# Double-placing the attention score tiles in PSUM for the context query blocks, and the matching relaxation of the score matmuls' wait

A Trainium2 kernel in raw Bass, reviewed for correctness before it was run.

## The reference

~~~python
import math
import jax, jax.numpy as jnp
from jax import lax
import numpy as np
D_MODEL = 1024
BATCH = 1
SEQ = 512
DEPTH = 2
CTX_LEN = 256
GRID_W = 64
HEAD_DIM = 64
N_HEADS_A = (D_MODEL // 2) // HEAD_DIM
N_KV_A = N_HEADS_A // 4
GQA_GROUP = N_HEADS_A // N_KV_A
WINDOW = 128
BLOCK = 128
BAND = BLOCK + 2 * WINDOW
CONV_CH = D_MODEL // 4
CONV_W = 3
DIFF_DIM = 32
N_HEADS_C = (D_MODEL // 4) // (2 * DIFF_DIM)
N_EXPERTS = 16
EXPERT_FF = D_MODEL
CAPACITY_FACTOR = 2
ROPE_THETA = 10000.0
EPS = 1e-6
NEG_INF = -1e30
A_Q = N_HEADS_A * HEAD_DIM
A_KV = N_KV_A * HEAD_DIM
C_QK = N_HEADS_C * 2 * DIFF_DIM
C_V = N_HEADS_C * 2 * DIFF_DIM
PROJ_SPLITS = (A_Q, A_KV, A_KV, CONV_CH, CONV_CH, CONV_CH, C_QK, C_QK, C_V)
PROJ_DIM = A_Q + 2 * A_KV + 3 * CONV_CH + 2 * C_QK + C_V
MIX_DIM = A_Q + CONV_CH + C_V
kernel_name = 'hybrid_parallel_heads_ec_moe_dit'
def _rmsnorm(x, g):
    xf = x.astype(jnp.float32)
    y = xf * lax.rsqrt(jnp.mean(xf * xf, axis=-1, keepdims=True) + EPS)
    return (y * g.astype(jnp.float32)).astype(x.dtype)
def _split_proj(p):
    outs, start = [], 0
    for w in PROJ_SPLITS:
        outs.append(p[..., start:start + w])
        start += w
    return outs
def _axial_angles(L, n):
    rows = L // GRID_W
    row = jnp.broadcast_to(jnp.arange(rows, dtype=jnp.float32)[:, None], (rows, GRID_W)).reshape(-1)
    col = jnp.broadcast_to(jnp.arange(GRID_W, dtype=jnp.float32)[None, :], (rows, GRID_W)).reshape(-1)
    inv = ROPE_THETA ** (-jnp.arange(0, n, 2, dtype=jnp.float32) / n)
    return row[:, None] * inv[None, :], col[:, None] * inv[None, :]
def _rotate(x, ang):
    shape = (1, ang.shape[0]) + (1,) * (x.ndim - 3) + (ang.shape[1],)
    cos = jnp.cos(ang).reshape(shape).astype(x.dtype)
    sin = jnp.sin(ang).reshape(shape).astype(x.dtype)
    x1, x2 = jnp.split(x, 2, axis=-1)
    return jnp.concatenate([x1 * cos - x2 * sin, x2 * cos + x1 * sin], axis=-1)
def _rope_2d(x):
    L, d = x.shape[1], x.shape[-1]
    ang_r, ang_c = _axial_angles(L, d // 2)
    xr, xc = jnp.split(x, 2, axis=-1)
    return jnp.concatenate([_rotate(xr, ang_r), _rotate(xc, ang_c)], axis=-1)
def _window_gqa(q, k, v, kc, vc, sink):
    B, L, H, dh = q.shape
    Lc = kc.shape[1]
    nblk = L // BLOCK
    qb = jnp.moveaxis((q * dh ** -0.5).reshape(B, nblk, BLOCK, N_KV_A, GQA_GROUP, dh), 1, 0)
    pad = ((0, 0), (WINDOW, WINDOW), (0, 0), (0, 0))
    kp = jnp.pad(k, pad)
    vp = jnp.pad(v, pad)
    sink_l = jnp.broadcast_to(sink.astype(jnp.float32).reshape(1, N_KV_A, GQA_GROUP, 1, 1),
                              (B, N_KV_A, GQA_GROUP, BLOCK, 1))
    def block(args):
        qi, i = args
        start = i * BLOCK
        kb = lax.dynamic_slice_in_dim(kp, start, BAND, axis=1)
        vb = lax.dynamic_slice_in_dim(vp, start, BAND, axis=1)
        qpos = start + jnp.arange(BLOCK)
        kpos = start - WINDOW + jnp.arange(BAND)
        ok = (jnp.abs(qpos[:, None] - kpos[None, :]) <= WINDOW) & (kpos >= 0)[None, :] & (kpos < L)[None, :]
        s_loc = jnp.einsum('bqkgd,bskd->bkgqs', qi, kb).astype(jnp.float32)
        s_loc = jnp.where(ok, s_loc, NEG_INF)
        s_ctx = jnp.einsum('bqkgd,bckd->bkgqc', qi, kc).astype(jnp.float32)
        p = jax.nn.softmax(jnp.concatenate([s_ctx, s_loc, sink_l], axis=-1), axis=-1).astype(v.dtype)
        return (jnp.einsum('bkgqc,bckd->bqkgd', p[..., :Lc], vc)
                + jnp.einsum('bkgqs,bskd->bqkgd', p[..., Lc:Lc + BAND], vb))
    out = lax.map(block, (qb, jnp.arange(nblk)))
    return jnp.moveaxis(out, 0, 1).reshape(B, L, H * dh)
def _ctx_gqa(qc, kc, vc, sink):
    B, Lc, H, dh = qc.shape
    qg = (qc * dh ** -0.5).reshape(B, Lc, N_KV_A, GQA_GROUP, dh)
    s = jnp.einsum('bqkgd,bckd->bkgqc', qg, kc).astype(jnp.float32)
    sink_l = jnp.broadcast_to(sink.astype(jnp.float32).reshape(1, N_KV_A, GQA_GROUP, 1, 1),
                              (B, N_KV_A, GQA_GROUP, Lc, 1))
    p = jax.nn.softmax(jnp.concatenate([s, sink_l], axis=-1), axis=-1)[..., :Lc].astype(vc.dtype)
    return jnp.einsum('bkgqc,bckd->bqkgd', p, vc).reshape(B, Lc, H * dh)
def _short_conv(h, gb, gc, w):
    L = h.shape[1]
    half = CONV_W // 2
    up = jnp.pad(gc * h, ((0, 0), (half, half), (0, 0)))
    y = sum(up[:, j:j + L] * w[j] for j in range(CONV_W))
    return gb * y
def _diff_weights(qi, K, lam):
    d = qi.shape[-1]
    s = jnp.einsum('bqhjd,bkhjd->bhjqk', qi * d ** -0.5, K).astype(jnp.float32)
    p = jax.nn.softmax(s, axis=-1)
    return p[:, :, 0] - lam * p[:, :, 1]
def _diff_attn_latent(q, k, v, kc, vc, lam):
    B, L, H, _, d = q.shape
    K = jnp.concatenate([kc, k], axis=1)
    V = jnp.concatenate([vc, v], axis=1)
    qb = jnp.moveaxis(q.reshape(B, L // BLOCK, BLOCK, H, 2, d), 1, 0)
    def block(qi):
        a = _diff_weights(qi, K, lam).astype(V.dtype)
        return jnp.einsum('bhqk,bkhe->bqhe', a, V)
    out = lax.map(block, qb)
    return jnp.moveaxis(out, 0, 1).reshape(B, L, H, 2 * d)
def _diff_attn_ctx(qc, kc, vc, lam):
    a = _diff_weights(qc, kc, lam).astype(vc.dtype)
    return jnp.einsum('bhqk,bkhe->bqhe', a, vc)
def _mixer(hx, hc, w_in, w_out, sink, conv_w, lam_p, subln, lam_init, need_ctx):
    B, L, _ = hx.shape
    Lc = hc.shape[1]
    qa, ka, va, cin, cb, cc, qd, kd, vd = _split_proj(hx @ w_in)
    qa_c, ka_c, va_c, cin_c, cb_c, cc_c, qd_c, kd_c, vd_c = _split_proj(hc @ w_in)
    ka_c = ka_c.reshape(B, Lc, N_KV_A, HEAD_DIM)
    va_c = va_c.reshape(B, Lc, N_KV_A, HEAD_DIM)
    ya = _window_gqa(_rope_2d(qa.reshape(B, L, N_HEADS_A, HEAD_DIM)),
                     _rope_2d(ka.reshape(B, L, N_KV_A, HEAD_DIM)),
                     va.reshape(B, L, N_KV_A, HEAD_DIM), ka_c, va_c, sink)
    yb = _short_conv(cin, cb, cc, conv_w)
    lp = lam_p.astype(jnp.float32)
    lam = jnp.exp(jnp.sum(lp[0] * lp[1])) - jnp.exp(jnp.sum(lp[2] * lp[3])) + lam_init
    kd_c = kd_c.reshape(B, Lc, N_HEADS_C, 2, DIFF_DIM)
    vd_c = vd_c.reshape(B, Lc, N_HEADS_C, 2 * DIFF_DIM)
    yd = _diff_attn_latent(_rope_2d(qd.reshape(B, L, N_HEADS_C, 2, DIFF_DIM)),
                           _rope_2d(kd.reshape(B, L, N_HEADS_C, 2, DIFF_DIM)),
                           vd.reshape(B, L, N_HEADS_C, 2 * DIFF_DIM), kd_c, vd_c, lam)
    yd = (_rmsnorm(yd, subln) * (1.0 - lam_init)).reshape(B, L, C_V)
    out_x = jnp.concatenate([ya, yb, yd], axis=-1) @ w_out
    if not need_ctx:
        return out_x, None
    yac = _ctx_gqa(qa_c.reshape(B, Lc, N_HEADS_A, HEAD_DIM), ka_c, va_c, sink)
    ybc = _short_conv(cin_c, cb_c, cc_c, conv_w)
    ydc = _diff_attn_ctx(qd_c.reshape(B, Lc, N_HEADS_C, 2, DIFF_DIM), kd_c, vd_c, lam)
    ydc = (_rmsnorm(ydc, subln) * (1.0 - lam_init)).reshape(B, Lc, C_V)
    out_c = jnp.concatenate([yac, ybc, ydc], axis=-1) @ w_out
    return out_x, out_c
def _ec_moe(h, router, w_gate, w_up, w_down):
    B, n, _ = h.shape
    cap = CAPACITY_FACTOR * n // N_EXPERTS
    aff = jax.nn.softmax((h @ router).astype(jnp.float32), axis=-1)
    g, idx = lax.top_k(jnp.swapaxes(aff, 1, 2), cap)
    bidx = jnp.arange(B)[:, None, None]
    xs = h[bidx, idx]
    a = jnp.einsum('becd,edf->becf', xs, w_gate)
    u = jnp.einsum('becd,edf->becf', xs, w_up)
    y = jnp.einsum('becf,efd->becd', jax.nn.silu(a) * u, w_down) * g[..., None].astype(h.dtype)
    return jnp.zeros_like(h).at[bidx, idx].add(y)
def setup_inputs(seed: int = 0) -> dict:
    key = jax.random.key(seed)
    ks = jax.random.split(key, 20)
    D = D_MODEL
    f32 = jnp.float32
    def nrm(k, shape, s):
        return jax.random.normal(k, shape, f32) * s
    return {
        'x': nrm(ks[0], (BATCH, SEQ, D), 1.0),
        'c': nrm(ks[1], (BATCH, D), 1.0),
        'ctx': nrm(ks[2], (BATCH, CTX_LEN, D), 1.0),
        'c_ctx': nrm(ks[3], (D,), 1.0),
        'w_ada': nrm(ks[4], (DEPTH, D, 6 * D), 0.5 * D ** -0.5),
        'b_ada': nrm(ks[5], (DEPTH, 6 * D), 0.02),
        'norm1': 1.0 + nrm(ks[6], (DEPTH, D), 0.02),
        'norm2': 1.0 + nrm(ks[7], (DEPTH, D), 0.02),
        'w_in': nrm(ks[8], (DEPTH, D, PROJ_DIM), D ** -0.5),
        'w_out': nrm(ks[9], (DEPTH, MIX_DIM, D), MIX_DIM ** -0.5),
        'attn_sink': nrm(ks[10], (DEPTH, N_HEADS_A), 0.5),
        'conv_w': nrm(ks[11], (DEPTH, CONV_W, CONV_CH), CONV_W ** -0.5),
        'diff_lambda': nrm(ks[12], (DEPTH, 4, DIFF_DIM), 0.1),
        'diff_subln': 1.0 + nrm(ks[13], (DEPTH, 2 * DIFF_DIM), 0.02),
        'router': nrm(ks[14], (DEPTH, D, N_EXPERTS), D ** -0.5),
        'w_gate': nrm(ks[15], (DEPTH, N_EXPERTS, D, EXPERT_FF), D ** -0.5),
        'w_up': nrm(ks[16], (DEPTH, N_EXPERTS, D, EXPERT_FF), D ** -0.5),
        'w_down': nrm(ks[17], (DEPTH, N_EXPERTS, EXPERT_FF, D), EXPERT_FF ** -0.5),
        'norm_final': 1.0 + nrm(ks[18], (D,), 0.02),
    }
def reference(x, c, ctx, c_ctx, w_ada, b_ada, norm1, norm2, w_in, w_out, attn_sink, conv_w,
              diff_lambda, diff_subln, router, w_gate, w_up, w_down, norm_final):
    silu_c = jax.nn.silu(c)
    silu_cc = jax.nn.silu(c_ctx)
    for l in range(DEPTH):
        need_ctx = l < DEPTH - 1
        mod_x = silu_c @ w_ada[l] + b_ada[l]
        mod_c = silu_cc @ w_ada[l] + b_ada[l]
        sh1, sc1, g1, sh2, sc2, g2 = jnp.split(mod_x[:, None, :], 6, axis=-1)
        csh1, csc1, cg1, csh2, csc2, cg2 = jnp.split(mod_c, 6, axis=-1)
        lam_init = 0.8 - 0.6 * math.exp(-0.3 * l)
        hx = _rmsnorm(x, norm1[l]) * (1.0 + sc1) + sh1
        hc = _rmsnorm(ctx, norm1[l]) * (1.0 + csc1) + csh1
        ox, oc = _mixer(hx, hc, w_in[l], w_out[l], attn_sink[l], conv_w[l], diff_lambda[l],
                        diff_subln[l], lam_init, need_ctx)
        x = x + g1 * ox
        hx2 = _rmsnorm(x, norm2[l]) * (1.0 + sc2) + sh2
        x = x + g2 * _ec_moe(hx2, router[l], w_gate[l], w_up[l], w_down[l])
        if need_ctx:
            ctx = ctx + cg1 * oc
            hc2 = _rmsnorm(ctx, norm2[l]) * (1.0 + csc2) + csh2
            ctx = ctx + cg2 * _ec_moe(hc2, router[l], w_gate[l], w_up[l], w_down[l])
    return _rmsnorm(x, norm_final)
_drawn_inputs = setup_inputs
def setup_inputs(seed=0):
    import zlib
    import numpy as np
    out = dict(_drawn_inputs(seed))
    spreads = {}
    factors = {'norm1': 5.367,
     'norm2': 6.235,
     'attn_sink': 8.0,
     'diff_subln': 190.915,
     'norm_final': 23.819,
     'diff_lambda': 2.739}
    for name, (base, spread) in spreads.items():
        noise = np.random.default_rng([zlib.crc32(name.encode()), seed]).standard_normal(out[name].shape)
        drawn = base * np.exp(spread * noise) if base else spread * noise
        out[name] = __import__('jax').numpy.asarray(drawn.astype(out[name].dtype))
    for name, factor in factors.items():
        out[name] = (out[name] * factor).astype(out[name].dtype)
    return out
~~~

## The kernel before

This version passed the check below.

Parts that the change does not touch are left out, as marked.

~~~python
import math
from contextlib import ExitStack
import numpy as np
import concourse.bass as bass
from concourse import mybir
F32 = mybir.dt.float32
F32R = mybir.dt.float32r
BF16 = mybir.dt.bfloat16
U32 = mybir.dt.uint32
ALU = mybir.AluOpType
ACT = mybir.ActivationFunctionType
AX_X = mybir.AxisListType.X
AX_XY = mybir.AxisListType.XY
P = 128
GRID_W = 64
ROPE_THETA = 10000.0
EPS = 1e-6
MASKED = -1e30
RING = 12
SLOT = 2048
HEAD = 64
DIFF = 32
CAPACITY_FACTOR = 2
CONV_W = 3
SMALL = 174
LAMBDAS = 256
# ... lines 27 to 48 left out
def small_columns(c, c_ctx, norm1, norm2, conv_w, diff_subln, b_ada, attn_sink, diff_lambda):
    rows = [a.reshape(-1, P) for a in (c, c_ctx, norm1, norm2, conv_w, np.tile(diff_subln, (1, 2)), b_ada)]
    flat = [np.broadcast_to(a.reshape(1, -1), (P, a.size)) for a in (attn_sink, diff_lambda)]
    return np.ascontiguousarray(np.concatenate([a.T for a in rows] + flat, 1))
def build_program(nc, x, ctx, w_ada, w_adat, w_ahead, c_rows, w_in, w_out, router, w_gate, w_up, w_down, norm_final, small_in, rope, numbers, out):
    DEPTH, D = w_adat.shape[0], x.shape[2]
    PROJ = 256 * w_in.shape[1]
    GROUPS = 12
    HEAD_GROUPS = w_ada.shape[1]
    SEQ, CTX = x.shape[1], ctx.shape[1]
    NX, NC = SEQ // P, CTX // P
    NB = NX + NC
    T = NB * P
    KD = D // P
    NE = router.shape[3]
    F = w_gate.shape[5]
    KF = F // P
    CAPX, CAPC = CAPACITY_FACTOR * SEQ // NE, CAPACITY_FACTOR * CTX // NE
    CAP = CAPX + CAPC
    HW = D // (2 * HEAD)
    NKV = HW // 4
    PAIRS = HW // 2
    HD = D // (8 * DIFF)
    NG = 2 * HD
    assert (D, F, KD, NX, NC, NE, HW, HD, PROJ) == (1024, 1024, 8, 4, 2, 16, 8, 4, 2304)
    assert (CAPX, CAPC) == (64, 32)
    UNITS_E = 12
    es = ExitStack()
    def sb(name, shape, dt=F32):
        return es.enter_context(nc.sbuf_tensor(name, shape, dt))
    def sem(name):
        return es.enter_context(nc.semaphore(name))
    res = nc.dram_tensor("residual", (T, D), F32, kind="Internal").ap()
    xnd = nc.dram_tensor("normed_rows", (T, D), F32, kind="Internal").ap()
    silu_row = nc.dram_tensor("silu_rows", (2, D), F32, kind="Internal").ap()
# ... lines 84 to 86 left out
    BIG = 7680
# ... lines 88 to 102 left out
    KEY_HALVES = [(0, 1, 4), (2, 3, 5)]
    NPROB = 6
    prob = [area(BIG + 9984 + 769 * n, 769) for n in range(NPROB)]
    PT = [area(BIG + 14598, 6, P), area(BIG + 15366, 6, P)]
    PT += [ring[:, 11, 768 * n:768 * n + 768].rearrange("p (a m) -> p a m", a=6) for n in range(2)]
    dout = ring[:, 10, 0:2 * T].rearrange("p (c m) -> p c m", c=2)
    WK = BIG + 14592
# ... lines 110 to 115 left out
    PADX, PADC = SEQ + 2, CTX + 2
    upad = area(BIG + 16134, 2, PADX + PADC)
    n_x = [area(BIG + at, D) for at in (7424, 8448, 10240)]
    n_n = [area(BIG + 11264 + D * n, D) for n in range(2)]
    n_j = area(BIG + 5376, D)
    AHEAD = 2
# ... lines 122 to 134 left out
    END_BANKS = [(6, 7), (5, 4), (0, 1), (3, 2)]
# ... lines 136 to 141 left out
    AHEAD_SLOTS = 2
    ahead_w = [area(BIG + 10240 + SLOT * n, 2, D) for n in range(AHEAD_SLOTS)]
    ahead_c = area(BIG + 14336, 2, D)
    ahead_p = [area(at, D).bitcast(BF16).rearrange("p (a k) -> p a k", a=2) for at in (BIG + 16640, BIG + 7424)]
    sqd = area(BIG + 8448, 2, T)
    xs = [[area(BIG + 5120 + 8 * CAP * n, 8, CAP) for n in range(2)], [area(MOE1 + 8 * CAPX * n, 8, CAPX) for n in range(2)]]
    hTs = [area(BIG + 5120 + 16 * CAP, 6, P), area(MOE1 + 16 * CAPX, 4, P)]
    LATE = [SLOT * n for n in range(6)]
    EXTRA = [LATE, [BIG + 11536 + SLOT * n for n in range(4)] + LATE[0:4] + [BIG + 9488]]
    EARLY = [0, 4]
# ... lines 152 to 156 left out
    LISTS = 80
# ... lines 158 to 192 left out
    first = sb("first", [P, NE])
    apart = sb("apart", [P, NE])
    token = sb("token", [P, NE])
    spread = sb("spread", [P, 4])
# ... lines 197 to 205 left out
    psum = es.enter_context(nc.psum_tensor("psum", [P, 4096], F32))
# ... lines 207 to 220 left out
    LONG_UNITS, LONG_SLOTS = w_adat.shape[1], 5
    AHEAD_UNITS = w_ahead.shape[1]
    assert 4 * HEAD_GROUPS == 2 * AHEAD_UNITS == 4 * NX
    LONG_CHUNK = 4 * HEAD_GROUPS
    LONG_CHUNKS = 2 * LONG_UNITS
# ... lines 226 to 228 left out
    for l in range(DEPTH):
# ... lines 230 to 235 left out
        turn = RING + len(EXTRA[l])
        plan(("exp", l), [None for m in range(UNITS_E * NE) if m % turn < RING])
    ahead_sum = sem("ahead_sum")
    ahead_landed = [sem(f"ahead_landed{s}") for s in range(AHEAD_SLOTS)]
# ... lines 240 to 248 left out
    TURN = [RING + len(x) for x in EXTRA]
    FIRST_IN_RING = 8
# ... lines 251 to 255 left out
    def long_place(l, m):
        turn, u = divmod(m, TURN[l])
        u = place_in_turn(l, u)
        if u < RING:
            n = where[("exp", l)] + u
            return ring[:, n % RING, :], landed[n % RING], 16 * (n // RING + 1 + turn)
        x = u - RING
        at = EXTRA[l][x]
        if l == 0:
            return arena[:, at:at + SLOT], extra_landed[EARLY[1] + x], 16 * (turn + 1)
        loads = len(range(RING + x - EARLY[1], UNITS_E * NE, TURN[0])) if x >= EARLY[1] else 0
        return arena[:, at:at + SLOT], extra_landed[x], 16 * (turn + 1 + loads)
    spare = [long_place(DEPTH - 1, UNITS_E * (NE - 2) + 9 + n)[0][:, 0:D] for n in range(2)]
    FGAIN_UNIT = UNITS_E * (NE - 2) + 8
    fgain = long_place(DEPTH - 1, FGAIN_UNIT)[0][:, 0:D]
    def spent(n):
        beside = UNITS_E * NE - len(range(where[("exp", 0)], where[("winA", 1)]))
        return n + beside * (n >= where[("winA", 1)])
    def slot(n, k):
# ... lines 275 to 281 left out
    def long_loaded(l, u):
        before = sum(len(range(u % LONG_SLOTS, LONG_UNITS, LONG_SLOTS)) for j in range(l))
        return long_landed[u % LONG_SLOTS], 16 * (before + u // LONG_SLOTS + 1)
    def long_summed(l, units):
        return long_sum, sum(LONG_CHUNKS * long_streams(j) for j in range(l)) + 2 * units * long_streams(l)
    LONG_A = [(0, 0, 4, 4, 5, 8, 8, 8), (0, 2, 2, 3, 3, 3, 4, 4)]
    LONG_D = [(7, 5, 5, 5, 5, 0, 0), (3, 3, 3, 2, 0, 0, 0)]
    for l in range(DEPTH):
        assert sum(LONG_A[l]) + sum(LONG_D[l]) == LONG_CHUNKS * long_streams(l)
    def arrive(e, n):
        e.wait_ge(landed[n % RING], 16 * (n // RING + 1))
    s_const = sem("const_made")
    s_cload = sem("const_loaded")
    s_lamr = sem("lambdas_then_router_loaded")
    s_cs = sem("silu_ready")
    s_row = sem("ada_row")
    s_adaT = sem("ada_transposed")
    s_col = sem("ada_col")
    s_lamx = sem("lambda_sums")
    dch = sem("dve_chain")
    ach = sem("act_chain")
    pch = sem("pool_chain")
    s_norm = [sem("norm_scales1"), sem("norm_scales2")]
    s_lam = sem("lambda_ready")
    s_nf = sem("final_gain_loaded")
    s_num = sem("first_then_all_numbers_loaded")
    f_sum = sem("final_summed")
    last_lat = sem("last_latents_down")
    lat_yg = sem("last_latents_gated")
    ahead_mm = sem("ahead_rows_summed")
    ahead_x = sem("ahead_rows_complete")
    first_in = [sem(f"first_in{j}") for j in range(3)]
    first_tab = sem("first_rope_table")
    lead_in = [sem(f"lead_in{j}") for j in range(3)]
    f_rms = sem("final_rms")
    f_out = sem("final_scaled")
    s_end = sem("out_stored")
    chains = {"d": 0, "a": 0, "p": 0}
    def dlink(e, ins):
        chains["d"] += 1
        ins.then_inc(dch, 1)
        e.wait_ge(dch, chains["d"])
    def alink(e, ins):
        chains["a"] += 1
        ins.then_inc(ach, 1)
        e.wait_ge(ach, chains["a"])
    def plink(e, ins):
        chains["p"] += 1
        ins.then_inc(pch, 1)
        e.wait_ge(pch, chains["p"])
    def nq(l):
        return NB if l < DEPTH - 1 else NX
    class Step:
        pass
    def attention(l):
        steps = []
        for kind in "DW":
            for b in range(nq(l)):
                for n in range(HD):
                    st = Step()
                    st.kind, st.b, st.n, st.i = kind, b, n, len(steps)
                    if b >= NX:
                        st.blocks = list(range(NX, NB))
                    elif kind == "D":
                        st.blocks = [j for half in KEY_HALVES for j in half]
                    else:
                        st.blocks = list(range(NX, NB)) + [j for j in (b - 1, b, b + 1) if 0 <= j < NX]
                    st.keys = P * len(st.blocks)
                    st.width = st.keys + (kind == "W")
                    st.pair = b * 2 + n // 2 if kind == "D" else 2 * nq(l) + b * 4 + n
                    st.closes = kind == "W" or n % 2 == 1
                    st.pt = [st.i % 4] if kind == "D" else [2 * (st.i % 2), 2 * (st.i % 2) + 1]
                    steps.append(st)
        return steps
    def scores_at(st, x):
        return 1024 * x
    def half_keys(st):
        return st.keys // 2
    def scored(st, x):
        s0 = scores_at(st, x)
        if st.kind == "W":
            return psum[:, s0:s0 + st.width]
        return psum[:, s0:s0 + 1024].rearrange("p (h k) -> p h k", h=2)[:, :, 0:half_keys(st)]
    def key_place(t):
        h = int(t in KEY_HALVES[1])
        return h, P * KEY_HALVES[h].index(t)
    def turned_at(st, x):
        return 2048 + x * st.keys
    def values_at(st):
        return 3584
    SQUARES_AT, SQUARE_CHUNKS = 1, 4
    def square_columns(l, c):
        n = nq(l) * P // 2
        return c % 2, slice(c // 2 * n, c // 2 * n + n), n
    def square_chunk(l, st):
        c = st.i - 4 * nq(l) - SQUARES_AT
        return square_columns(l, c) if st.kind == "W" and 0 <= c < SQUARE_CHUNKS else None
    SHIFT_MADE, SHIFT_SPREAD = 2, 3
    def shift_columns(l):
        return NE if l == DEPTH - 1 else 2 * NE
    ATT = [attention(l) for l in range(DEPTH)]
    def conv_plan(l):
        plan = []
        for j in range(6):
            cuts = (0, 3, 6, 8) if l == DEPTH - 1 and j < 4 else (0, 4, 8)
            plan += [(j, "main", range(a, b)) for a, b in zip(cuts, cuts[1:])]
        if l < DEPTH - 1:
            plan += [(j, "ctx", ks) for j in range(6) for ks in (range(4), range(4, 8))]
        return plan
    def conv_piece(l, i):
        plan = conv_plan(l)
        return plan[i] if 0 <= i < len(plan) else (None, None, range(0))
    def ends(ks):
        return len(ks) > 0 and ks[-1] == KD - 1
    def conv_results(l, i):
        return sum(ends(ks) for _, _, ks in conv_plan(l)[:max(i, 0)])
    def reader_before(l, i):
        mine = set(ATT[l][i].pt)
        return max([st.pair + 1 for st in ATT[l][:i] if mine & set(st.pt)], default=0)
    def list_groups(l):
        latents = (0, NX, (0, 32), CAPX)
        return [latents, (NX, NB, (64,), CAPC)] if l < DEPTH - 1 else [latents]
    LISTS_AT = 3840
    def across_at(l, r0):
        if r0 == 64:
            return 5 * 512
        if l == DEPTH - 1:
            return (3 - r0 // 32) * 512
        return (7 - r0 // 32) * 512 + 256
    def signals(l):
        n = nq(l)
        s = dict.fromkeys("xn rt nt hd ha kvc ta ke vdc tb kde".split(), NB)
        s |= dict.fromkeys("pa pb".split(), NB - 1)
        s |= dict.fromkeys("rope ropeb".split(), NX)
        s |= dict.fromkeys("qe qde x1 ort orc oxn ot od oa lp lc lg".split(), n)
        s |= dict.fromkeys("S nm exp".split(), 16 * n)
        s |= dict.fromkeys("rc scaled T c4".split(), 8 * n)
        s |= dict.fromkeys("rl first".split(), 4 * n)
        s |= dict.fromkeys("AV mix".split(), 6 * n)
        s |= dict(dsq=2, dnorm=SQUARE_CHUNKS, dss=SQUARE_CHUNKS, drt=SQUARE_CHUNKS)
        s |= dict(cm=6 if l < DEPTH - 1 else 3, cx=3, ce=conv_results(l, 99))
        s |= dict.fromkeys("li".split(), 1)
        s |= dict.fromkeys("asub aexp aff aT pad rows ri".split(), len(list_groups(l)))
        s |= dict(gl=16, xtl=3, xsl=3) if l < DEPTH - 1 else dict(gl=0, xtl=0, xsl=0)
        s |= dict.fromkeys("xt xm xs gc silu he th hs yg".split(), NE)
        gates = 3 if l < DEPTH - 1 else 2
        both = l < DEPTH - 1
        s |= dict(tab=16 * (l > 0), gx=gates, gxe=gates - 1, g2e=1, po=n - 1, gat=16 * NE, gc=NE)
        s |= dict(sc=16 * NE, sk=16 * NE, yf=NE + 1, gi=3 * (NE - 2), sa=0, ad=0) if both else dict(
            sc=0, sk=0, yf=0, gi=NE - 2, sa=2 * NE + 1, ad=2 * NE)
        s |= {f"nx{j}": 16 * len(range(j + 3, NB, 3)) for j in range(3)}
        s |= {f"{name}{j}": 16 * len(range(j, n, 3)) for j in range(3) for name in ("ox", "stx")}
        if l == DEPTH - 1:
# ... lines 435 to 437 left out
    SIGNALS = [signals(l) for l in range(DEPTH)]
# ... lines 439 to 446 left out
    LS = [Layer(l) for l in range(DEPTH)]
# ... lines 448 to 457 left out
    def lam_init(l):
        return 0.8 - 0.6 * math.exp(-0.3 * l)
    def row_x(l, t):
        return held[t] if l == DEPTH - 1 else o_x[t % 3]
# ... lines 462 to 475 left out
    def conv_done(l, j, part):
        if part == "main":
            if l < DEPTH - 1:
                return LS[l]("cm", j + 1)
            if j % 2 == 0:
                return LS[l]("cm", j // 2 + 1)
        elif j % 2 == 0:
            return LS[l]("cx", j // 2 + 1)
        return free, spent(where[("winC", l, j // 2)]) + 1
# ... lines 485 to 487 left out
    PAIR_LOOPS = (NE - 2) // 2
    def expert_loads(l, e):
        return ([(0, 0)] if e == 0 else []) + [(1, e)] + ([(0, e + 1)] if e < NE - 1 else []) + [(2, e)]
    def unit_no(l, e, m):
        return e * UNITS_E + (spent(where[("exp", l)]) + m)
    def body_experts(eng, written_out=False):
        yield 0, 0
# ... lines 495 to 506 left out
    def _(sp):
# ... lines 508 to 520 left out
        for l in range(DEPTH):
            base = where[("exp", l)]
            while n < base:
                if n == 2:
# ... lines 525 to 561 left out
            def load_long(which, expert, m0):
                for q in range(4):
                    m = m0 + q
                    dst, sem_of, _ = long_place(l, m)
                    if m < TURN[l] and place_in_turn(l, m) < RING:
                        sp.wait_ge(free, spent(base) + place_in_turn(l, m) + 1 - RING)
                    elif m >= TURN[l]:
                        sp.wait_ge(free, spent(base) + m + 1 - TURN[l])
                    if m == RING + EARLY[l]:
# ... lines 571 to 587 left out
            if l < DEPTH - 1:
                n = where[("winA", l + 1)]
        sp.wait_ge(free, spent(where[("exp", DEPTH - 1)]) + FGAIN_UNIT + 1)
        sp.wait_ge(*long_place(DEPTH - 1, UNITS_E * NE - 1)[1:])
        sp.dma_start(fgain, norm_final.rearrange("(a n) -> a n", a=1).broadcast_to([P, D])).then_inc(s_nf, 16)
# ... lines 593 to 597 left out
    def _(pool):
# ... lines 599 to 624 left out
        for l in range(DEPTH):
            L = LS[l]
# ... lines 627 to 649 left out
            for st in ATT[l]:
                if st.kind == "D":
                    pool.wait_ge(*L("rc", st.i + 1))
                    u = 2 * st.i
# ... lines 654 to 785 left out
    def _(act):
# ... lines 787 to 794 left out
        for l in range(DEPTH):
            L = LS[l]
# ... lines 797 to 869 left out
            def exponent(st, x):
# ... lines 871 to 874 left out
                p = prob[u % NPROB][:, 0:st.width]
                if st.kind == "D":
                    p = p.rearrange("p (h k) -> p h k", h=2)
                act.activation(p, scored(st, x), ACT.Exp,
                               bias=smx[:, 0, u % 8:u % 8 + 1], accum_out=smx[:, 1, u % 8:u % 8 + 1]
                               ).then_inc(L["exp"], 1)
            for i in range(len(steps) + 2):
                j, part, ks = conv_piece(l, i - 1)
                if ends(ks) and j < 2:
                    act.wait_ge(*conv_done(l, j, part))
                    at, n = (1, SEQ) if part == "main" else (PADX + 1, CTX)
                    act.activation(upad[:, j, at:at + n], bank(6, n), ACT.Copy).then_inc(L["ce"], 1)
                if i < len(steps):
                    exponent(steps[i], 0)
                    exponent(steps[i], 1)
                if i >= 2:
# ... lines 891 to 894 left out
                    for x, buf in enumerate(st.pt):
                        at, n = turned_at(st, x), len(st.blocks)
                        ins = act.activation(PT[buf][:, 0:n, :],
                                             psum[:, at:at + n * P].rearrange("p (a m) -> p a m", a=n), ACT.Copy)
                    ins.then_inc(L["c4"], 1)
            act.wait_ge(*L("dss", SQUARE_CHUNKS))
# ... lines 901 to 963 left out
    def _(pe):
# ... lines 965 to 967 left out
        def kept_awake(n):
            for _ in range(n):
                mm(bank(6).rearrange("p (a m) -> p a m", a=4), identb[:], identb[:].unsqueeze(1).broadcast_to([P, 4, P]),
                   start=True, stop=True)
        def ada_mm(gi, at=0):
            l, g = ada_order[gi]
            if gi:
                pe.wait_ge(s_row, gi)
            for h in range(2):
                n = where[("ada", l, g)] + h
                arrive(pe, n)
                for j in range(4):
                    ins = mm(psum[32 * j:32 * j + 32, at:at + 512], cs[:, 4 * h + j, :], slot(n, 4)[:, j, :], start=h == 0,
                             stop=h == 1)
                ins.then_inc(free, 1)
# ... lines 983 to 1004 left out
        for l in range(DEPTH):
            L = LS[l]
            last = l == DEPTH - 1
            for i in range(NB + 2):
# ... lines 1009 to 1016 left out
                if 1 <= i <= NB:
# ... lines 1018 to 1023 left out
                    for j in range(3):
                        if last and t >= NX and j < 2:
                            continue
                        if t == 0:
                            arrive(pe, where[("winA", l)] + j)
                        dst = bank(2 + t % 2, 256, 256 * j) if j < 2 else bank(4 + t % 2, 256)
                        for k in range(KD):
                            ins = mm(dst, hT[:, k, toks(t)], slot(where[("winA", l)] + j, 8)[:, k, :], start=k == 0,
                                     stop=k == KD - 1)
                        if t == (NX if last and j < 2 else NB) - 1:
                            ins.then_inc(free, 1)
                        elif j == 2:
                            ins.then_inc(L["pa"], 1)
                        if t == 0 and j == 0:
                            turn_block(l, 1)
                if i >= 2:
                    t = i - 2
                    if t < NX:
                        pe.wait_ge(*L("rope", t + 1))
                    else:
                        pe.wait_ge(*L("kvc", t + 1))
                    if t >= 1:
                        if not (last and t >= NX):
                            pe.wait_ge(*L("ke", t))
                        elif t > NX:
                            pe.wait_ge(*L("ke", t - 1))
                        pe.wait_ge(*L("qe", min(t, nq(l))))
                    if t < nq(l):
                        for a in range(4):
                            tr(bank(6, P, a * P), rq[t % 2][:, a * P:(a + 1) * P], ident[:])
                    kbank = keys_bank(l, t)
                    tr(bank(kbank, P), rk[t % 2][:, 0:P], ident[:])
                    tr(bank(kbank, P, P), rk[t % 2][:, P:2 * P], ident[:]).then_inc(L["ta"], 1)
            for i in range(NB + 1):
                if i < NB:
                    t = i
                    if t < 2:
                        pe.wait_ge(*L("kvc", NB - 1 + t))
                    else:
                        pe.wait_ge(*L("vdc", t - 1))
                        pe.wait_ge(*L("ropeb", min(t - 1, NX)))
                    for j in range(3):
                        if last and t >= NX and j < 1:
                            continue
                        if t == 0:
                            arrive(pe, where[("winD", l)] + j)
                        dst = bank(2 + t % 2, 256, 256 * j) if j < 2 else bank(4 + t % 2, 256)
                        for k in range(KD):
                            ins = mm(dst, hT[:, k, toks(t)], slot(where[("winD", l)] + j, 8)[:, k, :], start=k == 0,
                                     stop=k == KD - 1)
                        if t == (NX if last and j < 1 else NB) - 1:
                            ins.then_inc(free, 1)
                        elif j == 2:
                            ins.then_inc(L["pb"], 1)
                if i >= 1:
                    t = i - 1
                    if t < NX:
                        pe.wait_ge(*L("ropeb", t + 1))
                    else:
                        pe.wait_ge(*L("vdc", t + 1))
                    if t == 0:
                        pe.wait_ge(*L("ke", NB))
                        pe.wait_ge(*L("qe", nq(l)))
                    else:
                        pe.wait_ge(*L("kde", t))
                        pe.wait_ge(*L("qde", min(t, nq(l))))
                    for a in range(0 if t < nq(l) else 2, 4):
                        ins = tr(bank(6 + a // 2, P, (a % 2) * P), rq[t % 2][:, a * P:(a + 1) * P], ident[:])
                    ins.then_inc(L["tb"], 1)
            steps = ATT[l]
            def scores(st):
                if st.i:
                    pe.wait_ge(*L("exp", 2 * st.i))
                if st.kind == "D":
                    k0, n = key_place(st.blocks[0])[1], half_keys(st)
                    for h in range(2):
                        for x in range(2):
                            rows = slice(64 * h + 32 * x, 64 * h + 32 * x + 32)
                            s0 = scores_at(st, x) + 512 * h
                            ins = mm(psum[:, s0:s0 + n], qd[st.n % 2][rows, st.n // 2, toks(st.b)],
                                     kd[rows, st.n, k0:k0 + n], start=True, stop=True)
                            if h:
                                ins.then_inc(L["S"], 1)
                    return
                near = st.blocks[NC:]
                t0 = near[0] * P if near else 0
                pieces = [(0, CTX, SEQ)]
                if near:
                    pieces += [(256, 256, t0)]
                if len(near) == 3:
                    pieces += [(512, P, t0 + 256)]
                for at, n, k0 in pieces:
                    for x in range(2):
                        s0 = scores_at(st, x) + at
                        rows = slice(64 * x, 64 * x + 64)
                        mm(psum[:, s0:s0 + n], qT[rows, st.n, toks(st.b)], kTd[rows, st.n // 2, k0:k0 + n], start=True,
                           stop=at == 0)
                for x in range(2):
                    s0 = scores_at(st, x)
                    if len(near) == 3:
                        mm(psum[:, s0 + 256:s0 + 384], identb[:], masks[:, 0, :], start=False, stop=True)
                        mm(psum[:, s0 + 512:s0 + 640], identb[:], masks[:, 1, :], start=False, stop=True)
                    elif near and st.b == 0:
                        mm(psum[:, s0 + 384:s0 + 512], identb[:], masks[:, 1, :], start=False, stop=True)
                    elif near:
                        mm(psum[:, s0 + 256:s0 + 384], identb[:], masks[:, 0, :], start=False, stop=True)
                    h = 2 * st.n + x
                    mm(psum[:, s0 + st.keys:s0 + st.keys + 1], sinkp[:, 16:17].broadcast_to([P, P]),
                       sinkp[:, HW * l + h:HW * l + h + 1], start=True, stop=True).then_inc(L["S"], 1)
            def beside(i):
                j, part, ks = conv_piece(l, i)
                if part:
                    tile, cc = j // 2, j % 2
                    if ks[0] == 0 and conv_results(l, i):
                        pe.wait_ge(*L("ce", conv_results(l, i)))
                    if cc == 0 and part == "main" and ks[0] == 0:
                        arrive(pe, where[("winC", l, tile)])
                    t0, n = (0, SEQ) if part == "main" else (SEQ, CTX)
                    for k in ks:
                        ins = mm(bank(6, n), slot(where[("winC", l, tile)], 8)[:, k, cc * P:(cc + 1) * P],
                                 hT[:, k, t0:t0 + n], start=k == 0, stop=k == KD - 1)
                    if ends(ks):
                        if cc and part == ("main" if last else "ctx"):
                            ins.then_inc(free, 1)
                        else:
                            ins.then_inc(L["cm" if part == "main" else "cx"], 1)
            def turn(st):
                pe.wait_ge(*L("scaled", st.i + 1))
                if st.i:
                    pe.wait_ge(*L("c4", st.i))
                if st.kind == "W" and steps[st.i - 1].kind == "D":
                    pe.wait_ge(*L("ce", conv_results(l, 99)))
                for x in range(len(st.pt)):
                    at = turned_at(st, x)
                    for m in range(len(st.blocks)):
                        ins = tr(psum[:, at + m * P:at + (m + 1) * P], prob[(2 * st.i + x) % NPROB][:, m * P:(m + 1) * P],
                                 ident[:])
                ins.then_inc(L["T"], 1)
            def values(st):
                pe.wait_ge(*L("c4", st.i + 1))
                if st.pair:
                    pe.wait_ge(*L("mix", st.pair))
# ... lines 1166 to 1172 left out
                if st.i == SHIFT_SPREAD:
                    n = shift_columns(l)
                    mm(psum[:, a0 + 256:a0 + 256 + n], spread[:, 0:1].broadcast_to([P, P]), shift_part[:, 0:n], start=True,
                       stop=True)
                bufs = st.pt if st.kind == "W" else steps[st.i - 1].pt + st.pt
                for n, kb in enumerate(st.blocks):
                    for x in range(2):
                        if st.kind == "D":
                            v = vd_sb[:, kb, (st.n - 1 + x) * 64:(st.n + x) * 64]
                        else:
                            v = v_sb[:, kb, (st.n // 2) * 64:(st.n // 2) * 64 + 64]
                        ins = mm(psum[64 * x:64 * x + 64, a0:a0 + P], v, PT[bufs[x]][:, n, :], start=n == 0,
                                 stop=n == len(st.blocks) - 1)
                ins.then_inc(L["AV"], 1)
            def first_gates(r, ks):
# ... lines 1188 to 1198 left out
            for i in range(len(steps) + 3):
                if i < len(steps):
                    scores(steps[i])
                beside(i)
                if i >= 3 and steps[i - 3].closes and steps[i - 3].kind == "D":
                    values(steps[i - 3])
                if i == len(steps) + 1:
                    pe.wait_ge(*L("exp", 2 * len(steps)))
                    first_gates(0, range(0, 4))
                if 2 <= i < len(steps) + 2:
                    turn(steps[i - 2])
                if i == len(steps) + 2:
                    first_gates(0, range(4, 8))
                if i >= 3 and steps[i - 3].kind == "W":
                    values(steps[i - 3])
                if not last and 0 <= len(steps) - 2 - i < 4:
# ... lines 1215 to 1283 left out
            def slots_across(g):
                pe.wait_ge(*L("pad", g + 1))
                for r0 in list_groups(l)[g][2]:
                    at = across_at(l, r0)
                    mm(psum[:, at:at + NE], vpad[r0:r0 + NE, :], sel[r0:r0 + NE, :], start=True, stop=True)
                    ins = mm(psum[:, at + NE:at + 2 * NE], ipad[r0:r0 + NE, :], sel[r0:r0 + NE, :], start=True, stop=True)
                ins.then_inc(L["rows"], 1)
            for i in range(nq(l) + 1):
# ... lines 1292 to 1370 left out
            def context_mid(k):
                return hTs[l][:, 4 + k % 2, 32 * (k // 2):32 * (k // 2) + 32]
            def part_of(e, m0, b, lhs, latents, before=None):
                for q in range(4):
                    weights, sem_of, value = long_place(l, UNITS_E * e + m0 + q)
                    pe.wait_ge(sem_of, value)
                    for kk in range(2):
                        k = 2 * q + kk
                        if before:
                            before(k)
                        w = weights[:, kk * D:(kk + 1) * D]
                        for j in range(4):
# ... lines 1383 to 1492 left out
    def _(dve):
# ... lines 1494 to 1542 left out
        def long_sums(l, first, count):
            n = long_streams(l)
            for o in range(first, first + count):
# ... lines 1546 to 1549 left out
                if j == 0 and s == 0:
                    dve.wait_ge(*long_loaded(l, u))
                before = long_summed(l, 0)[1] + o
                if before >= 3:
                    dve.wait_ge(long_sum, before - 2)
                stt(products[:, o % 3, :], long_slot(l, u % LONG_SLOTS)[:, j, :], 1.0, c_row(l, s), ALU.mult, ALU.mult,
                    accum_out=mod[:, l, LONG_CHUNK + c, s:s + 1]).then_inc(long_sum, 1)
# ... lines 1557 to 1576 left out
        def normed(l, t):
            L = LS[l]
# ... lines 1579 to 1589 left out
        def swap_sin(src, n, dim, tab, tmp):
            h = dim // 4
            S = tab[:, dim:2 * dim]
# ... lines 1593 to 1599 left out
        for l in range(DEPTH):
            L = LS[l]
# ... lines 1602 to 1604 left out
            for i in range(NB + 2):
# ... lines 1606 to 1615 left out
                if 1 <= i <= NB and i - 1 < NX:
# ... lines 1617 to 1623 left out
                    C = swap_sin(bank(2 + t % 2), HW, HEAD, tab, rtmp)
# ... lines 1625 to 1643 left out
            for i in range(NB + 1):
                long_sums(l, sum(LONG_A[l]) + sum(LONG_D[l][:i]), LONG_D[l][i])
                if i < NX:
# ... lines 1647 to 1653 left out
                    C = swap_sin(bank(2 + t % 2), 16, DIFF, ropet[:, t, 2 * HEAD:], rtmp)
# ... lines 1655 to 1658 left out
                if i >= 1:
                    t = i - 1
                    dve.wait_ge(*L("tb", t + 1))
                    h, at = key_place(t)
                    heads = kd[HEAD * h:HEAD * h + HEAD, :, at:at + P].rearrange("p (a x) m -> p x a m", x=2)
                    for x in range(2):
                        ins = dve.tensor_copy(heads[:, x], psum[HEAD * x:HEAD * x + HEAD, 3584:3840]
# ... lines 1666 to 1670 left out
            def maximum(st, x):
                u = 2 * st.i + x
                dve.wait_ge(*L("S", u + 1))
                dve.tensor_reduce(smx[:, 0, u % 8:u % 8 + 1], scored(st, x), axis=AX_X if st.kind == "W" else AX_XY, op=ALU.max,
                                  negate=True).then_inc(L["nm"], 1)
            def weights(st):
# ... lines 1677 to 1689 left out
            def mixed(st):
# ... lines 1691 to 1695 left out
                if square_chunk(l, st):
                    cc, cols, n = square_chunk(l, st)
                    dve.tensor_copy(sqd[:, cc, cols], psum[:, a0 + P:a0 + P + n]).then_inc(L["dss"], 1)
                dve.tensor_copy((dout[:, st.n // 2, :] if st.kind == "D" else mixc(st.n))[:, toks(st.b)],
                                psum[:, a0:a0 + P]).then_inc(L["mix"], 1)
            def strips(part):
# ... lines 1702 to 1722 left out
            for i in range(len(steps) + 4):
                j, part, ks = conv_piece(l, i - 1)
                if ends(ks) and j >= 2:
                    convolved(j, part)
                if i >= 4 and steps[i - 4].kind == "W":
                    mixed(steps[i - 4])
                if 1 <= i <= len(steps):
                    st = steps[i - 1]
                    u = 2 * st.i % 8
                    p0, p1 = weights(st)
                    dve.wait_ge(*L("exp", 2 * st.i + 2))
                    dve.reciprocal(smx[:, 2, u:u + 2], smx[:, 1, u:u + 2]).then_inc(L["rc"], 1)
                    dve.wait_ge(*L("rc", st.i + 1))
                    if st.kind == "D":
                        r = smx[:, 2, u + 1:u + 2]
                        tt(r, r, nlam[:, l:l + 1], ALU.mult).then_inc(L["rl"], 1)
# ... lines 1739 to 1741 left out
                if i < len(steps):
                    maximum(steps[i], 0)
                    maximum(steps[i], 1)
                if 1 <= i <= len(steps) and steps[i - 1].kind == "D":
                    st = steps[i - 1]
                    u = 2 * st.i % 8
# ... lines 1748 to 1750 left out
                    stt(p0, p1, smx[:, 2, u + 1:u + 2], p0, ALU.mult, ALU.add).then_inc(L["scaled"], 1)
                if i >= 3 and i - 3 < len(steps) and steps[i - 3].closes and steps[i - 3].kind == "D":
                    mixed(steps[i - 3])
                if ends(ks) and j // 2 == 1:
# ... lines 1755 to 1822 left out
            def latents_merged():
                dve.wait_ge(*L("rows", 1))
                dlink(dve, dve.tensor_copy(high[:], psum[:, across_at(l, 32):across_at(l, 32) + 2 * NE]))
                tt(first[:], low_v, high[:, 0:NE], ALU.is_ge)
                dlink(dve, tt(apart[:], low_i, high[:, NE:2 * NE], ALU.subtract))
                dlink(dve, tt(apart[:], apart[:], first[:], ALU.mult))
                tt(gT[:, 0, :], low_v, high[:, 0:NE], ALU.max)
                dlink(dve, tt(token[:], high[:, NE:2 * NE], apart[:], ALU.add))
                dve.tensor_copy(iT[0:CAPX, :], token[0:CAPX, :]).then_inc(L["ri"], 1)
                ts(jT[:, 0, :], token[:], spread[:, 0:1], spread[:, 1:2], ALU.mult, ALU.add)
# ... lines 1833 to 1908 left out
            def rows_out(e, units_done):
                ends = last and isinstance(e, int) and e == NE - 1
                if ends:
                    dve.wait_ge(*L("yg", e))
                elif last:
                    dve.wait_ge(*L("sa", e * 2 + 1))
                else:
# ... lines 1916 to 2032 left out
_INS = ["x", "ctx", "w_ada", "w_adat", "w_ahead", "c_rows", "w_in", "w_out", "router", "w_gate", "w_up", "w_down", "norm_final"]
_SMALL = ["c", "c_ctx", "norm1", "norm2", "conv_w", "diff_subln", "b_ada", "attn_sink", "diff_lambda"]
HEAD_COLUMNS = 2048
# ... lines 2036 to 2038 left out
def kernel(**inputs):
# ... lines 2040 to 2058 left out
    args = [nc.dram_tensor(n, a.shape, mybir.dt.from_np(a.dtype), kind="ExternalInput").ap()
            for n, a in arrays.items()]
    args.append(nc.dram_tensor("out_y", shape, F32, kind="ExternalOutput").ap())
# ... lines 2062 to 2065 left out
~~~

## The change

Query blocks of the context attend to only two key blocks, so their scores fill a small part of the four PSUM banks kept for scores. The change gives successive narrow steps alternate places: 512 columns apart for the window kind and 256 columns apart for the differential kind. TensorE may then write the scores of step i once the exponentials of step i-2 are done, instead of waiting for those of step i-1. `scored` follows the same placement, so the maximum on VectorE and the exponential on ScalarE read the right columns.

~~~diff
--- before.py
+++ after.py
@@ -352,17 +352,21 @@
                     st.closes = kind == "W" or n % 2 == 1
                     st.pt = [st.i % 4] if kind == "D" else [2 * (st.i % 2), 2 * (st.i % 2) + 1]
                     steps.append(st)
         return steps
+    def narrow(st):
+        return len(st.blocks) == NC
     def scores_at(st, x):
-        return 1024 * x
+        other = 512 if st.kind == "W" else 256
+        return 1024 * x + (other * (st.i % 2) if narrow(st) else 0)
     def half_keys(st):
         return st.keys // 2
     def scored(st, x):
         s0 = scores_at(st, x)
         if st.kind == "W":
             return psum[:, s0:s0 + st.width]
-        return psum[:, s0:s0 + 1024].rearrange("p (h k) -> p h k", h=2)[:, :, 0:half_keys(st)]
+        at = s0 - 1024 * x
+        return psum[:, 1024 * x:1024 * x + 1024].rearrange("p (h k) -> p h k", h=2)[:, :, at:at + half_keys(st)]
     def key_place(t):
         h = int(t in KEY_HALVES[1])
         return h, P * KEY_HALVES[h].index(t)
     def turned_at(st, x):
@@ -1090,10 +1094,15 @@
                     for a in range(0 if t < nq(l) else 2, 4):
                         ins = tr(bank(6 + a // 2, P, (a % 2) * P), rq[t % 2][:, a * P:(a + 1) * P], ident[:])
                     ins.then_inc(L["tb"], 1)
             steps = ATT[l]
+            def apart(st):
+                before = steps[st.i - 1]
+                return narrow(st) and narrow(before) and st.kind == before.kind
             def scores(st):
-                if st.i:
+                if st.i >= 2 and apart(st):
+                    pe.wait_ge(*L("exp", 2 * st.i - 2))
+                elif st.i:
                     pe.wait_ge(*L("exp", 2 * st.i))
                 if st.kind == "D":
                     k0, n = key_place(st.blocks[0])[1], half_keys(st)
                     for h in range(2):
~~~

## The check

The check is the build for the chip, then a run in the instruction-level simulator with its race detector on. The run must end, and the outputs must be finite and agree with the reference within bounds. The ways it can end:

A. it passes
B. a data race: two accesses to the same memory (SBUF, PSUM or DRAM) that nothing orders, a PSUM bank conflict among them
C. a semaphore race: a wait that different increments can meet, or an increment or clear that is not ordered with a wait and can change what the wait sees
D. deadlock or hang: instructions wait on each other for ever, whether the build finds the cycle, the simulator stops, or the run times out
E. NaN or inf turns up in an output or on the way
F. wrong values: finite, but they differ from the reference by more than the check allows
G. a read of memory that was never written or still holds another tile's data, or an access out of bounds
H. the build refuses the kernel: no space, an operand or instruction that the hardware rules do not allow, or a check of the builder such as low-precision accumulation
I. the chip stops the program with an error

## The review, before the run

**Which steps change.** `narrow` needs two key blocks. Only layer 0 has such steps, since `nq(1)` is 4. There they are D steps 16..23 and W steps 40..47. `apart` also needs the previous step to be narrow and of the same kind, so the relaxed wait applies to steps 17..23 and 41..47. Steps 16, 24 and 40 keep the full wait `exp >= 2*st.i`. Layer 1 is unchanged.

**Counts.** ScalarE increments `exp` twice per step, in order. `exp >= 2*st.i - 2` therefore proves that steps 0..i-2 have been read by both the maximum and the exponential. A place returns after two steps, so its own bytes are never overwritten early. No wait is stronger than before, so no new cycle can arise. `S` stays cumulative and ordered.

**Indices.** For a narrow odd D step, TensorE writes at `1024*x + 256 + 512*h`, 128 columns wide. `scored` gives `at = 256` and takes `256:384` of each half, which is the same place. For W, `s0 = 1024*x + 512*(i%2)` with width 257, sink column included, stays inside one bank. These places are inside banks 0..3, which the wide steps already use.

**Names.** `def apart(st)` shares a name with the tensor `apart = sb("apart", ...)`. It is local to the TensorE function, so `latents_merged` on VectorE still sees the tensor.

**Accumulation bits.** Every narrow matmul has `start=True, stop=True`, and nothing accumulates into these columns. Clearing the bank's bits leaves the neighbour's data intact.

**W banks.** Even steps use banks 0 and 2, odd steps banks 1 and 3. TensorE writing step i and the readers of step i-1 are in different banks. This is safe.

**D banks: the place that deserves the least trust.** A D step uses both banks of each x, one per key half. An offset of 256 columns does not leave the bank:
- Step 16, x=0: columns 0..127 of bank 0 and 512..639 of bank 1.
- Step 17, x=0: columns 256..383 of bank 0 and 768..895 of bank 1.
- For x=1 the same holds in banks 2 and 3.

All 128 partitions are written, so every quadrant is shared. The Trainium skill's page "PSUM — Partial Sum Buffer" says that two engines on one bank and quadrant collide even at disjoint columns, and that the guard must be by bank rather than by address.

What could order `scores(17)` against the readers of step 16?
- Its own wait is `exp >= 32`, which covers steps up to 15. Step 16's exponentials are increments 33 and 34.
- The preceding `turn(steps[14])` waits `scaled >= 15`. VectorE issues that after the maximum of step 15 and before the maximum of step 16.
- `beside(16)` waits `ce >= 8`. ScalarE makes that copy before `exponent(steps[16], 0)`.
- `values` waits on `c4` and `mix` of older steps.

None of them covers step 16. Once `exp` reaches 32, TensorE may write banks 0..3. VectorE waits for the same value, does the small reciprocal work and then runs `maximum(steps[16], ...)` on those banks, and ScalarE follows. The old `exp >= 2*st.i` was the only guard.

VectorE against ScalarE is still safe. VectorE waits `exp >= 2*st.i + 2` for step i-1 before the maximum of step i, so those two never meet in one bank across steps.

**Existing discipline.** The visible earlier code separates unordered accesses by bank: `across_at` picks separate banks, phase outputs alternate `bank(2 + t % 2)`, and the x=0 and x=1 scores sit in different bank pairs. The D offset is the exception.

**Numerics.** Values are unchanged if the accesses do not collide; no byte overlap exists.

The remaining doubt is whether the detector judges PSUM by bank or only by bytes. A smaller doubt is whether a part left out uses banks 1 or 3 during the last W steps.

Chances: A 0.15, B 0.78, C 0.01, D 0.01, E 0.005, F 0.02, G 0.01, H 0.01, I 0.005

Forecast: B

## The result

The version failed with a data race.

~~~text
PsumBankConflict: PSUM bank conflict (core 0): PE WRITE(psum) and the earlier DVE READ(psum) both use PSUM bank 0, partitions 0-31, and nothing orders them: the earlier instruction is DVE instruction #317 and engine PE is only synchronized with DVE instructions through #314. Two engines may not access one 2048-byte PSUM bank within the same 32-partition quadrant at the same time, reads included and whether or not their bytes overlap (here partitions 0-127 on DVE and 0-127 on PE): the bank is one single-ported RAM per partition and the hardware does not arbitrate. On trn2 the NEFF runs to completion and NRT reports TRAINIUM_NC_ERROR_TYPE_PSUM_COLLISION (NRT_EXEC_COMPLETED_WITH_ERR, code 1004), a colliding read can return corrupted data and a colliding Activation or DVE write is mostly dropped; measured for every pairing of a PE write, an Activation read or write and a DVE read or write in one block, clean across quadrants and across banks. Order the two with a semaphore wait, or put them on different banks. (neuron-cc's scheduler fences such pairs, in a pass concourse does not run; Tile serializes the accesses to each PSUM bank.)
Prior Instruction I-11815 : DVE TensorReduce wait:S[S]>=33 out=[dt.float32@smx_set:[[24, 128], [1, 1]]] in=[dt.float32@psum_set:[[4096, 128], [512, 2], [1, 128]]] op=AluOpType.max axis=AxisListType.XY negate=True  update:S[nm]++1
Current Instruction I-3493 :  PE Matmult wait:S[exp]>=32 out=[dt.float32@psum_set+256:[[4096, 128], [1, 128]]] in=[dt.float32@arena_set+16768:[[27408, 32], [1, 128]], dt.float32@ring_set+18944:[[24576, 32], [1, 128]]] start_tensor_calc=True stop_tensor_calc=True tile_size=(32, 128) tile_position=(0, 0) 
~~~

## The repair

A later version passed the same check. Against the failing version:

~~~diff
--- before.py
+++ after.py
@@ -348,30 +348,28 @@
                         st.blocks = list(range(NX, NB)) + [j for j in (b - 1, b, b + 1) if 0 <= j < NX]
                     st.keys = P * len(st.blocks)
                     st.width = st.keys + (kind == "W")
                     st.pair = b * 2 + n // 2 if kind == "D" else 2 * nq(l) + b * 4 + n
                     st.closes = kind == "W" or n % 2 == 1
                     st.pt = [st.i % 4] if kind == "D" else [2 * (st.i % 2), 2 * (st.i % 2) + 1]
                     steps.append(st)
         return steps
     def narrow(st):
-        return len(st.blocks) == NC
+        return st.kind == "W" and len(st.blocks) == NC
     def scores_at(st, x):
-        other = 512 if st.kind == "W" else 256
-        return 1024 * x + (other * (st.i % 2) if narrow(st) else 0)
+        return 1024 * x + (512 * (st.i % 2) if narrow(st) else 0)
     def half_keys(st):
         return st.keys // 2
     def scored(st, x):
         s0 = scores_at(st, x)
         if st.kind == "W":
             return psum[:, s0:s0 + st.width]
-        at = s0 - 1024 * x
-        return psum[:, 1024 * x:1024 * x + 1024].rearrange("p (h k) -> p h k", h=2)[:, :, at:at + half_keys(st)]
+        return psum[:, s0:s0 + 1024].rearrange("p (h k) -> p h k", h=2)[:, :, 0:half_keys(st)]
     def key_place(t):
         h = int(t in KEY_HALVES[1])
         return h, P * KEY_HALVES[h].index(t)
     def turned_at(st, x):
         return 2048 + x * st.keys
     def values_at(st):
         return 3584
     SQUARES_AT, SQUARE_CHUNKS = 1, 4
     def square_columns(l, c):
@@ -1090,20 +1088,19 @@
                         pe.wait_ge(*L("qe", nq(l)))
                     else:
                         pe.wait_ge(*L("kde", t))
                         pe.wait_ge(*L("qde", min(t, nq(l))))
                     for a in range(0 if t < nq(l) else 2, 4):
                         ins = tr(bank(6 + a // 2, P, (a % 2) * P), rq[t % 2][:, a * P:(a + 1) * P], ident[:])
                     ins.then_inc(L["tb"], 1)
             steps = ATT[l]
             def apart(st):
-                before = steps[st.i - 1]
-                return narrow(st) and narrow(before) and st.kind == before.kind
+                return narrow(st) and narrow(steps[st.i - 1])
             def scores(st):
                 if st.i >= 2 and apart(st):
                     pe.wait_ge(*L("exp", 2 * st.i - 2))
                 elif st.i:
                     pe.wait_ge(*L("exp", 2 * st.i))
                 if st.kind == "D":
                     k0, n = key_place(st.blocks[0])[1], half_keys(st)
                     for h in range(2):
                         for x in range(2):
~~~

## Which parts matter

Each of these was run through the same check:

- only the part of the repair at lines 357 to 360 (from `return len(st.blocks) == NC`) of the failing version: passed the check
- only the part of the repair at lines 367 to 368 (from `at = s0 - 1024 * x`) of the failing version: failed with a data race, as before
- only the part of the repair at lines 1099 to 1100 (from `before = steps[st.i - 1]`) of the failing version: failed with a data race, as before

## Why

The fault is the differential kind's share of the new placement, together with the weaker wait it was meant to allow. The lines are `other = 512 if st.kind == "W" else 256`, `return len(st.blocks) == NC` and `pe.wait_ge(*L("exp", 2 * st.i - 2))`.

A PSUM bank holds 512 fp32 columns. For the window kind the offset of 512 moves an odd step into the next bank: x=0 alternates between banks 0 and 1, x=1 between banks 2 and 3. For the differential kind an offset of 256 stays inside the bank. Each x already uses two banks, one per key half, so all four banks are shared by successive steps:

- Step 16, x=0 uses columns 0..127 and 512..639.
- Step 17, x=0 uses columns 256..383 and 768..895.
- Both lie in banks 0 and 1, and x=1 repeats this in banks 2 and 3.

The two instructions in the message can be counted out. The reader waits `S[S]>=33`. `maximum` waits for `u + 1` with `u = 2 * st.i + x`, so u is 32, which is step 16 with x=0. Its input is two runs of 128 at stride 512 from column 0, as `scored` gives for that step. The writer waits `S[exp]>=32`, which is `2 * st.i - 2` for step 17. Step 16 also waits for 32, through the full wait, but an even step has no offset, and the output here is at column 256. It is the first matmul of step 17, with h=0 and x=0.

The events run as follows. When step 15's second exponential brings `exp` to 32, TensorE may write step 16, which raises `S`, and the wait of step 17 is then already met. VectorE waits for the same 32 before its reciprocal for step 15, and only then issues the maximum of step 16. Nothing orders that read of bank 0 before TensorE's write to bank 0. The waits between the two score calls do not help: `turn` of step 14 needs `scaled >= 15`, which VectorE raises before the maximum of step 16. The old wait would have been `exp >= 34`, reached only after step 16 had been read.

The repair makes `narrow` true only for the window kind and drops the 256 offset from `scores_at`. Differential steps then fail `apart` and take `exp >= 2*st.i` again, so the missing order is restored. This cures the race. The window kind keeps both the alternate places and the earlier start, in alternate banks as before.

The part runs decide which lines matter. The part at lines 357 to 360, covering `narrow` and `scores_at`, passed alone. The part in `scored` failed alone with the same race: for a differential step both forms name the same columns, `256:384` and `768:896` for x=0 when the offset is 256. The part in `apart` also failed alone. The kind comparison it removes was redundant, since the only narrow differential steps, 16 to 23, are followed by step 24, a latent window step with four blocks.

Within the part that passed, the two changes were not run separately. By the code, the changed `narrow` alone should suffice, because the 256 offset can then never be used (not run). The changed `scores_at` alone, with the old `narrow`, would give step 17 an offset of 512 under the weaker wait: its first key half for x=0 would land on columns 512..639, which hold step 16's second key half (not run).

## On a chip

It would also do harm on a chip whenever the two accesses overlap in time. The page "PSUM — Partial Sum Buffer" of the Trainium skill reports that a TensorE write meeting another engine's access in one bank and quadrant raises an error (status 1004) even at disjoint columns, and that colliding reads mostly return wrong data. Nothing shown settles how often the two would overlap in this kernel.

## The review in hindsight

The review named the fault, the two steps and the letter. The deciding step was to turn the offset into banks: "An offset of 256 columns does not leave the bank", with the columns of steps 16 and 17 written side by side.

It then searched for another order instead of stopping at the shared bank. It worked through `turn(steps[14])`, `beside(16)` and `values`, and found that "None of them covers step 16". Its prediction that VectorE, released by the same `exp` value of 32, would still have the maximum of step 16 to run is the pair in the tool's message.

The window kind was judged safe because its offset equals a whole bank, and the repair keeps exactly that part. The main doubt it left open, whether the detector judges by bank or by bytes, is closed by the message's words "whether or not their bytes overlap".

## What to carry to other kernels

When a change gives a buffer a second place in PSUM and weakens a wait in return, convert both places to bank numbers. Disjoint columns are not enough; two engines' accesses, reads included, must be in different banks (or different quadrants) or be ordered. If one formula serves several layouts, do this for each layout: here the same idea was sound for a tile lying in one bank and failed for a tile spread over two.
